# A change to a kernel

A Trainium2 kernel in raw Bass. Each change is traced through the code before it is run; then its result is given, and at the end why.

## The inputs

From the reference program:

~~~python
D_MODEL = 1024
BATCH = 1
SEQ = 1024
DEPTH = 1
DEC_BATCH = 8
DEC_SEQ = 4
PAST_LEN = 8192
PAGE_SIZE = 128
HEAD_DIM = 64
N_HEADS = 8
D_ATTN = N_HEADS * HEAD_DIM
D_CONV = D_MODEL - D_ATTN
CONV_WIDTH = 3
WINDOWS = (128, 512, 2048)
DILATIONS = (1, 4, 16)
MAX_WINDOW = max(WINDOWS)
Q_BLOCK = 128
D_IN = 3 * D_ATTN + 3 * D_CONV
D_FF = -(-8 * D_MODEL // (3 * 256)) * 256
RMS_EPS = 1e-6
ATTN_SCALE = HEAD_DIM ** -0.5
NEG_INF = -1e30
kernel_name = "hymba_longnet_shortconv_step"
_drawn_inputs = setup_inputs
def setup_inputs(seed: int = 0) -> dict:
    key = jax.random.key(seed)
    ks = jax.random.split(key, 16)
    f32 = jnp.float32
    n_buf = min(MAX_WINDOW, PAST_LEN)
    def nrm(k, shape, scale):
        return jax.random.normal(k, shape, f32) * scale
    return {
        'x_prompt': nrm(ks[0], (BATCH, SEQ, D_MODEL), 1.0),
        'x_sample': nrm(ks[1], (DEC_BATCH, DEC_SEQ, D_MODEL), 1.0),
        'state_attn_k': nrm(ks[2], (DEPTH, DEC_BATCH, n_buf, N_HEADS, HEAD_DIM), 1.0),
        'state_attn_v': nrm(ks[3], (DEPTH, DEC_BATCH, n_buf, N_HEADS, HEAD_DIM), 1.0),
        'state_conv': nrm(ks[4], (DEPTH, DEC_BATCH, CONV_WIDTH - 1, D_CONV), 1.0),
        'norm_mix_g': 1.0 + nrm(ks[5], (DEPTH, D_MODEL), 0.01),
        'w_in': nrm(ks[6], (DEPTH, D_MODEL, D_IN), D_MODEL ** -0.5),
        'w_conv': nrm(ks[7], (DEPTH, CONV_WIDTH, D_CONV), CONV_WIDTH ** -0.5),
        'w_out': nrm(ks[8], (DEPTH, D_ATTN + D_CONV, D_MODEL), (D_ATTN + D_CONV) ** -0.5),
        'norm_ffn_g': 1.0 + nrm(ks[9], (DEPTH, D_MODEL), 0.01),
        'w_gate': nrm(ks[10], (DEPTH, D_MODEL, D_FF), D_MODEL ** -0.5),
        'w_up': nrm(ks[11], (DEPTH, D_MODEL, D_FF), D_MODEL ** -0.5),
        'w_down': nrm(ks[12], (DEPTH, D_FF, D_MODEL), D_FF ** -0.5),
        'norm_final_g': 1.0 + nrm(ks[13], (D_MODEL,), 0.01),
    }
def setup_inputs(seed=0):
    import zlib
    import numpy as np
    out = dict(_drawn_inputs(seed))
    spreads = {}
    factors = {'norm_mix_g': 3.827,
     'norm_ffn_g': 39.864,
     'norm_final_g': 30.028,
     'state_attn_k': 2.942,
     'state_attn_v': 3.572}
    for name, (base, spread) in spreads.items():
        noise = np.random.default_rng([zlib.crc32(name.encode()), seed]).standard_normal(out[name].shape)
        drawn = base * np.exp(spread * noise) if base else spread * noise
        out[name] = __import__('jax').numpy.asarray(drawn.astype(out[name].dtype))
    for name, factor in factors.items():
        out[name] = (out[name] * factor).astype(out[name].dtype)
    return out
~~~

## The kernel

This version passes the check below. Parts that the changes do not touch are left out, as marked.

~~~python
from contextlib import ExitStack
import numpy as np
import concourse.bass as bass
from concourse import mybir
F32 = mybir.dt.float32
F32R = mybir.dt.float32r
I32 = mybir.dt.int32
I16 = mybir.dt.int16
ALU = mybir.AluOpType
ACT = mybir.ActivationFunctionType
AX = mybir.AxisListType
P = 128
D = 1024
KT = D // P
PROMPT = 1024
NB, NT = 8, 4
SAMP = NB * NT
TOK = PROMPT + SAMP
NC = 3
CH = TOK // NC
# ... lines 21 to 24 left out
GROUPS = FF // (2 * P)
EPS = 1e-6
# ... lines 27 to 33 left out
HALF = ROW // 2
QK_UNITS, V_UNITS, CONV_UNITS, OUT_UNITS, FFN_UNITS = 8, 4, 12, 8, 6 * GROUPS
# ... lines 36 to 39 left out
RING = 3
STAGE = 2
QK_JOBS = QK_UNITS * NC
VT = PROMPT // P + 1
V_JOBS = 2 * VT
CONV_JOBS = CONV_UNITS * NC
IN_JOBS = QK_JOBS + V_JOBS + CONV_JOBS
def f32(ap):
    return ap.bitcast(F32)
def build(nc, xT, w, gains, taps, conv_state, state_k, state_v, yT, kT, v_out, conv_tail):
    with ExitStack() as ctx:
        def sb(name, shape, dt=F32):
            return ctx.enter_context(nc.sbuf_tensor(name, shape, dt))
        def sem(name):
            return ctx.enter_context(nc.semaphore(name))
        with nc.sbuf_tensor("late", [P, 2, KT, TOK], F32) as late:
# ... lines 56 to 61 stand in the diff
        w_hi = sb("w_hi", [P, RING, 1024], F32R)
        w_lo = sb("w_lo", [P, RING, 1024], F32R)
        with nc.sbuf_tensor("v_buf", [P, 2, 2048], F32) as v_buf:
            pass
        pt_hi = sb("pt_hi", [P, KT, 256], F32R)
        pt_lo = sb("pt_lo", [P, KT, 256], F32R)
        out32 = sb("out32", [P, 4, CH])
# ... lines 69 to 71 left out
        ident = sb("ident", [P, P])
        ones = sb("ones", [P, P])
        g_sb = sb("g_sb", [P, 3, KT])
        taps_sb = sb("taps_sb", [P, 4, 3])
# ... lines 76 to 81 stand in the diff
        q_blk = sb("q_blk", [P, 4, NB, NT * HEADS])
        row_i, row_f = sb("row_i", [P, 4], I32), sb("row_f", [P, 4])
        slope_i = sb("slope_i", [P, 1], I32)
        slope_n = sb("slope_n", [P, 1])
        key_i, own_i = sb("key_i", [P, KEYS], I16), sb("own_i", [P, 2, SAMP], I16)
        col_i = sb("col_i", [P, 16], I32)
        s_neg, s_sum, s_rec = (sb(n, [P, 2]) for n in ("s_neg", "s_sum", "s_rec"))
        head_mask = sb("head_mask", [P, HEADS, HD])
        head_i = head_mask[:, :, :].bitcast(I32)
        sel_t = sb("sel_t", [P, 16])
# ... lines 92 to 97 stand in the diff
        sq6 = [sq[i // NC][:, CH * (i % NC):CH * (i % NC) + CH] for i in range(6)]
        last_hi, last_lo = (t[:, 0:4, :].rearrange("p k t -> p (k t)") for t in (pt_hi, pt_lo))
        silu = work[:, 2112:2112 + 2 * TOK].rearrange("p (f t) -> p f t", f=2)
        h_c, acc_c = work[:, 0:TOK], work[:, TOK:2 * TOK]
        u_c = work[:, 2 * TOK:2 * TOK + 2 + PROMPT + 6 * NB]
# ... lines 103 to 131 left out
        ps = ctx.enter_context(nc.psum_tensor("ps", [P, 8, 512], F32))
        q_d = nc.dram_tensor("q_d", [4, P, TOK], F32).ap()
        consts_in = sem("consts_in")
        x_in = [sem(f"x_in{k}") for k in range(KT)]
        w_in = [sem(f"w_in{i}") for i in range(STAGE)]
        rows_stored = [sem(f"rows_stored{i}") for i in range(OUT_RING)]
        k_ld, v_ld = [sem("k_ld0"), sem("k_ld1")], [sem("v_ld0"), sem("v_ld1")]
        qk_in, v_in = [sem("qk_in0"), sem("qk_in1")], [sem("v_in0"), sem("v_in1")]
        x2_in = [sem(f"x2_in{k}") for k in range(KT)]
        y_out = sem("y_out")
# ... lines 142 to 148 stand in the diff
        job_done = sem("job_done")
# ... lines 150 to 156 stand in the diff
        dve_chain = sem("dve_chain")
# ... lines 158 to 172 stand in the diff
            t, h, k0, nk = FILLS[f]
            if h == 2:
                return o_mixed[(t // 2 - 1) % 2], ps[:, 4 + f % 3, 0:256]
# ... lines 176 to 178 left out
        def _(sp):
            def unit(u, slot=None):
                if slot is not None or u >= STAGE:
                    sp.wait_ge(w_split, 2 * (u - STAGE) + 2)
                s = u % STAGE if slot is None else slot
                sp.dma_start(w_stage[:, s, :], w[u]).then_inc(w_in[s], 16)
# ... lines 185 to 192 left out
            def load_keys(m):
                b, hp = divmod(m, 4)
                if m >= 2:
                    sp.wait_ge(s_scored, m - 1)
                sp.dma_start(k_ring[m % 2][:, :, SAMP * (1 - b):SAMP * (1 - b) + KEYS],
                             state_k[hp, :, 4 * b:4 * b + 4, :]).then_inc(k_ld[m % 2], 16)
            def load_values(n):
                b, i = divmod(n, KBLK)
                if n >= 2:
                    sp.wait_ge(s_pv, n - 1)
                sp.dma_start(v_ring[n % 2], state_v[i, :, 4 * b:4 * b + 4, :]).then_inc(v_ld[n % 2], 16)
# ... lines 204 to 220 stand in the diff
                    unit(12)
                if tt == VT - 1:
                    unit(13 + vb)
# ... lines 224 to 226 left out
            sp.wait_ge(job_done, QK_JOBS + V_JOBS)
# ... lines 228 to 268 left out
            for g in (2, 3):
                unit(25 + g)
                sp.wait_ge(scored, KT * (g - 1))
                load_queries_keys(g)
                sp.wait_ge(pv_done, 4 * (g - 1))
                load_pair_values(g)
            sp.wait_ge(turned, fills_through(STEPS))
            for k in range(KT):
                sp.dma_start(res[:, k, :], xT[:, k, :]).then_inc(x2_in[k], 16)
            for u in range(OUT0 + 3 + STAGE, 37):
                unit(u)
            with sp.Fori(0, 10) as it:
                for s in range(6):
                    unit(6 * it + 37 + s, (37 + s) % STAGE)
# ... lines 283 to 289 stand in the diff
            sp.wait_ge(y_out, 16 * (NC * KT + 1))
        @block.gpsimd
        def _(pool):
            chain = Chain(pool, pool_chain)
            chain(pool.memset(ident[:, :], 0.0))
            pool.memset(ones[:, :], 1.0).then_inc(made, 1)
            chain(pool.affine_select(out=ident[:, :], in_=ident[:, :], compare_op=ALU.not_equal, fill=1.0,
                                     base=0, pattern=[[-1, P]], channel_multiplier=1))
            def split(u, slot, stage, arrived, released, hi=None, lo=None):
                pool.wait_ge(w_in[stage], arrived)
                if released is not None:
                    pool.wait_ge(job_done, released)
# ... lines 302 to 316 left out
            pool.iota(own_i[:, :, :], pattern=[[16, 2], [-1, SAMP]], base=0, channel_multiplier=0)
            pool.iota(key_i[:, 0:KEYS - PAST + FAR], pattern=[[-16, FAR // 16], [-1, NT]], base=PAST, channel_multiplier=0)
            pool.iota(key_i[:, KEYS - PAST + FAR:], pattern=[[-1, PAST - FAR]], base=PAST - FAR, channel_multiplier=0)
            pool.iota(age_i[:, :], pattern=[[-1, 1024]], base=896, channel_multiplier=1).then_inc(made, 1)
# ... lines 321 to 331 stand in the diff
            for u in range(3, OUT0 + 1):
                straight(u)
# ... lines 334 to 392 left out
        def _(pe):
            def unit_ready(u):
                pe.wait_ge(w_split, 2 * u + 2)
            def three_pass(out, unit_slot, k, wcols, rhs_hi, rhs_lo, first, last):
                w = (last_hi, last_lo) if unit_slot is None else (w_hi[:, unit_slot], w_lo[:, unit_slot])
                hi, lo = w[0][:, wcols], w[1][:, wcols]
                pe.matmul(out, hi, rhs_hi, start=first, stop=False)
                pe.matmul(out, hi, rhs_lo, start=False, stop=False)
                return pe.matmul(out, lo, rhs_hi, start=False, stop=last)
            def tile_job(bank, c, slot):
                for k in range(KT):
                    mm = three_pass(ps[:, bank, 0:CH], slot, k, slice(P * k, P * k + P),
# ... lines 405 to 424 stand in the diff
                pe.wait_ge(own_put, m + 1)
                pe.wait_ge(k_ld[m % 2], 16 * (m // 2 + 1))
                if m == 4:
                    pe.wait_ge(s_copied, 3)
                for half in range(2):
                    for j in range(4):
                        mm = pe.matmul(ps[32 * j:32 * j + 32, half, 0:HALF], q_blk[:, hp, 4 * b + j, :],
                                       k_ring[m % 2][:, j, HALF * half:HALF * half + HALF], start=(hp == 0), stop=(hp == 3))
                mm.then_inc(s_scored, 1)
            def sample_turn(b):
                first, own = SAMP * (1 - b), KEYS * b
                pe.wait_ge(s_exped, b + 1)
                for i in range(KBLK):
                    mm = pe.transpose(ps[:, i // 4, P * (i % 4):P * (i % 4) + P],
# ... lines 439 to 448 left out
            def sample_values(n):
                b, i = divmod(n, KBLK)
                pe.wait_ge(v_ld[n % 2], 16 * (n // 2 + 1))
                for j in range(4):
                    mm = pe.matmul(ps[32 * j:32 * j + 32, 2, :], s_turn[:, i, 32 * j:32 * j + 32], v_ring[n % 2][:, j, :],
                                   start=False, stop=(i == KBLK - 1))
                mm.then_inc(s_pv, 1)
            def sample_channels(b):
                pe.wait_ge(s_weighed, b + 1)
                for n in range(4):
                    mm = pe.matmul(ps[:, 2, 16 * n:16 * n + 16], o_b[:, P * n:P * n + P], sel_t[:, :],
                                   start=True, stop=True)
                mm.then_inc(s_chan, 1)
            for i in range(V_JOBS):
                j, vb, tt = QK_JOBS + i, i // VT, i % VT
                m = P if tt < VT - 1 else SAMP
# ... lines 465 to 471 stand in the diff
                    wc = slice(256 * (k % 4), 256 * (k % 4) + 256)
                    out = ps[0:m, IN_BANK + i % 6, 0:256]
                    pe.matmul(out, act_hi[:, k, tk], hi[:, wc], start=(k == 0), stop=False)
                    pe.matmul(out, act_hi[:, k, tk], lo[:, wc], start=False, stop=False)
                    mm = pe.matmul(out, act_lo[:, k, tk], hi[:, wc], start=False, stop=(k == KT - 1))
                mm.then_inc(job_done, 1)
                if i in SCORES_BEHIND:
                    sample_scores(SCORES_BEHIND.index(i))
            def scores(t):
# ... lines 481 to 491 left out
                for half in range(1 if n <= 512 else 2):
                    width = min(n - 512 * half, 512)
                    for h in range(2):
                        r = slice(HD * h, HD * h + HD)
                        mm = pe.matmul(ps[:, 2 * h + half, 0:width], st_q[g % 2][r, P * i:P * i + P],
                                       st_k[g % 2][r, 512 * half:512 * half + width], start=True, stop=True)
                mm.then_inc(scored, 1)
            def turn(t):
                for f in range(fills_through(t - 1), fills_through(t)):
# ... lines 501 to 514 left out
                    for k in range(nk):
                        mm = pe.transpose(ps[:, 4 + f % 3, P * k:P * k + P],
                                          prow(t, h)[:, P * (k0 + k):P * (k0 + k) + P], ident[:, :])
                    mm.then_inc(turned, 1)
            def values(u, part):
# ... lines 520 to 528 left out
                for k in range(half * part, half * part + half):
                    qs = slice(P, 256) if k == i else slice(0, 256)
                    for h in range(2):
                        r = slice(HD * h, HD * h + HD)
                        mm = pe.matmul(ps[r, 7, qs], st_v[g % 2][:, k, r], p_turn[h][u % 2][:, k, qs],
# ... lines 534 to 536 left out
            def out_job(j):
# ... lines 538 to 546 left out
                for i, k in enumerate((4, 5, 6, 7, 0, 1, 2, 3)):
# ... lines 548 to 550 left out
                    mm = three_pass(ps[:, j % 6, 0:CH], (OUT0 + n) % RING, k, slice(P * k, P * k + P),
                                    hi[:, k % 4, cols(c)], lo[:, k % 4, cols(c)], i == 0, i == KT - 1)
# ... lines 553 to 559 stand in the diff
            for cj in range(CONV_JOBS):
                n, c = divmod(cj, NC)
                if c == 0:
                    unit_ready(CONV0 + n)
                conv_bank_free(cj - CONV_RING)
                tile_job(conv_bank(cj), c, n % RING)
# ... lines 566 to 572 stand in the diff
                for m in range(4):
                    if cj == LATE_SCORES_BEHIND[m]:
                        sample_scores(4 + m)
                if cj == 16:
# ... lines 577 to 608 left out
            def sum_of_squares(which, c):
                pe.wait_ge((h_ss, last_ss)[which], chunk_end(which, c))
                if which == 0 and c == 2:
                    pe.wait_ge(mean_sq, NC + 1)
                bank = 6 + c % 2 if which == 0 else c
                pe.matmul(ps[:, bank, 0:CH], ones[:, :], ssum[:, cols(c)], start=True, stop=True).then_inc(ss_all, 1)
# ... lines 615 to 617 left out
                    sum_of_squares(0, SUMS_BEHIND.index(j))
            def gate_up(it, g, first=False):
# ... lines 620 to 626 stand in the diff
                        tile_job(3 * (n % 2) + c, c, None if n == 3 else (FFN0 + n) % RING)
                        if i == 0:
# ... lines 629 to 641 left out
            def down(it, g, last=False):
# ... lines 643 to 649 left out
                for i in range(NC * KT):
# ... lines 651 to 656 left out
                    for f in range(2):
# ... lines 658 to 663 left out
                        mm = pe.matmul(out, lo, x_hi, start=False, stop=(f == 1))
# ... lines 665 to 676 left out
        def _(act):
            def copy(out, in_):
# ... lines 679 to 714 stand in the diff
                               accum_out=s_sum[:, b:b + 1]).then_inc(s_exped, 1)
            def sample_turned(b):
                act.wait_ge(s_turned, b + 1)
                if b:
                    act.wait_ge(s_pv, KBLK)
# ... lines 720 to 748 stand in the diff
                act.activation(prow(t, h), prow(t, h), ACT.Exp, scale=-1.0, bias=row_neg[:, x:x + 1],
                               accum_out=row_sum[:, x:x + 1]).then_inc(exped, 1)
# ... lines 751 to 779 left out
            def square(which, j):
                n, c = H_ORDERS[which][j]
                act.wait_ge(h_done, NC * KT * which + j + 1)
                if j >= 6:
                    act.wait_ge((h_ss, last_ss)[which], j - 5)
                act.activation(sq6[j % 6], res[:, n, cols(c)], ACT.Square).then_inc(h_sq, 1)
            def first_silu():
                for i, (f, c) in enumerate(FIRST_GATES):
                    act.wait_ge(job_done, OUT_JOB0 + 24 + FIRST_JOBS.index((f, c)) + 1)
                    yield act.activation(silu[:, f, cols(c)], ps[:, 3 * f + c, 0:CH], ACT.Silu).then_inc(silu_done, 1)
            first_silus = first_silu()
            for j in range(NC * KT):
                square(0, j)
# ... lines 793 to 809 stand in the diff
                    for _ in first_silus:
                        pass
                for i in range(0 if first else 6):
                    f, c = divmod(i, NC)
                    act.wait_ge(job_done, job + i + 1)
                    act.wait_ge(hid_lo, 12 * it + 6 * (g - 1) + i + 1)
                    act.activation(silu[:, f, cols(c)], ps[:, 3 * f + c, 0:CH], ACT.Silu).then_inc(silu_done, 1)
# ... lines 817 to 832 left out
        def _(dve):
# ... lines 834 to 870 left out
            def table_steps():
                yield from key_steps()
                yield from count_steps(count8, age_i[:, :], age_i[:, :], work[:, 2048:2560].bitcast(I16),
# ... lines 874 to 884 stand in the diff
                    chain(dve.reciprocal(rstd[:, cols(c)], rstd[:, cols(c)]))
                dve.scalar_tensor_tensor(dst, res[:, k, cols(c)], g_sb[:, which, k:k + 1], rstd[:, cols(c)],
                                         ALU.mult, ALU.mult).then_inc(y_done, 1)
# ... lines 888 to 915 stand in the diff
                b, hp = divmod(m, 4)
                if m >= 2:
# ... lines 918 to 925 stand in the diff
                    if n == 0:
                        dve.wait_ge(q_zeroed, 1)
                    if n < 4:
                        for hh in range(2):
                            r = slice(HD * hh, HD * hh + HD)
                            dve.tensor_copy(q_blk[r, n, :, :].rearrange("p b (t h) -> p b t h", t=NT)[:, :, :, 2 * n + hh],
# ... lines 932 to 938 stand in the diff
                    put_own(1)
                if j - QK_JOBS in SCORES_BEHIND:
# ... lines 941 to 947 stand in the diff
                    for c in range(OUT_RING):
                        dve.wait_ge(rows_stored[c], 16 * ROWS_STORED[c])
                else:
                    dve.wait_ge(s_turned, b)
                dve.tensor_tensor_reduce(
                    s_row.rearrange("p (a n) -> p a n", a=2), ps[:, 0:2, 0:HALF],
                    key_bias[:, SAMP * b:SAMP * b + ROW].rearrange("p (a n) -> p a n", a=2), -HD ** -0.5, 3e38,
                    ALU.add, ALU.min, s_neg[:, b:b + 1]).then_inc(s_biased, 1)
            def sample_weighed(b):
# ... lines 957 to 959 left out
                dve.scalar_tensor_tensor(o_b, ps[:, 2, :], s_rec[:, b:b + 1],
                                         head_mask[:, :, :].rearrange("p h d -> p (h d)"), ALU.mult,
                                         ALU.mult).then_inc(s_weighed, 1)
            def sample_kept(b):
                dve.wait_ge(s_chan, b + 1)
# ... lines 965 to 970 stand in the diff
                    dve.wait_ge(h_copied, NC * p + c + 1)
                    gate = ps[:, conv_bank(cj), 0:CH]
                    if c < NC - 1:
                        dve.tensor_tensor(u_c[:, 2 + CH * c:2 + CH * c + CH], gate, h_c[:, cols(c)],
                                          ALU.mult).then_inc(c_used, 1)
                    else:
                        n = CH - SAMP
                        chain(dve.tensor_tensor(u_c[:, 2 + CH * c:2 + PROMPT], gate[:, 0:n], h_c[:, CH * c:PROMPT], ALU.mult))
                        dve.tensor_tensor(u_s[:, :, 2:6], gate[:, n:CH].rearrange("p (b t) -> p b t", b=NB),
                                          h_c[:, PROMPT:].rearrange("p (b t) -> p b t", b=NB),
                                          ALU.mult).then_inc(c_used, 1)
                chain(dve.tensor_copy(u_s[:, :, 0:2], cst_sb[:, p, :, :]))
                dve.wait_ge(c_used, NC * p + NC)
            def conv_taps(p):
# ... lines 985 to 987 left out
                for k in range(3):
                    w_k = taps_sb[:, p, k:k + 1]
                    for acc, u in ((acc_c[:, 0:PROMPT], u_c[:, k:k + PROMPT]), (acc_s, u_s[:, :, k:k + NT])):
                        if k == 0:
# ... lines 992 to 997 stand in the diff
            def conv_out(p, c):
                cj = 9 * p + 2 * NC + c
                dve.wait_ge(job_done, QK_JOBS + V_JOBS + cj + 1)
                dve.tensor_tensor(acc_c[:, cols(c)], ps[:, conv_bank(cj), 0:CH], acc_c[:, cols(c)],
                                  ALU.mult).then_inc(b_used, 1)
# ... lines 1003 to 1146 left out
class Chain:
    def __init__(self, eng, sem):
        self.eng, self.sem, self.base, self.n = eng, sem, 0, 0
    def __call__(self, ins):
        ins.then_inc(self.sem, 1)
        self.n += 1
        self.eng.wait_ge(self.sem, self.base + self.n)
    def loop(self, it, per, turns):
        self.base, self.per, self.turns = it * per, per, turns
        return self.n
# ... lines 1157 to 1163 stand in the diff
FIRST_GATES = [(f, c) for c in range(NC) for f in range(2)]
FIRST_JOBS = [(n, c) for c in range(NC) for n in range(4)]
H_ORDERS = [OUT_ORDER, LAST_ORDER]
CONV_RING = 5
OUT_RING = 4
IN_BANK = 2
# ... lines 1170 to 1173 left out
VALUES_BEHIND = [3, 5, 7, 9, 10, 11, 13]
LATE_VALUES_BEHIND = [19, 20, 21, 22, 23, 25, 26]
# ... lines 1176 to 1182 stand in the diff
    return max(j for j, (n, cc) in enumerate(H_ORDERS[which]) if cc == c) + 1
def jobs_through(u):
    if u < QK_UNITS:
# ... lines 1186 to 1202 left out
def conv_bank(cj):
    return 3 + cj % CONV_RING
def kept_through(j):
    return sum((2 if n < 4 else 1) for n, c in QK_ORDER[:j + 1] if c == NC - 1)
# ... lines 1207 to 1223 left out
    by = 1 if FILLS[f][2] else 0
    return by, sum(1 for g in FILLS[:f + 1] if (1 if g[2] else 0) == by)
# ... lines 1226 to 1286 left out
~~~

## The check

Each version is built for the chip and then run in the instruction-level simulator with its race detector on. The run must end, and the outputs must be finite and agree with the reference within bounds. A version can fail by a data race, a semaphore race, a deadlock, NaN or inf, wrong values, a read of memory that it has not written, or a refusal by the build. The simulator fills memory that was never written with NaN and refuses most reads of bytes that still belong to an earlier tile.

## Change 1, to the kernel above

~~~diff
--- before.py
+++ after.py
@@ -56,6 +56,8 @@
             pass
         act_hi = sb("act_hi", [P, KT, TOK], F32R)
         act_lo = sb("act_lo", [P, KT, TOK], F32R)
+        with nc.sbuf_tensor("early", [P, 2, 4, TOK], F32) as early:
+            pass
         pair_hi = sb("pair_hi", [P, 4, TOK], F32R)
         pair_lo = sb("pair_lo", [P, 4, TOK], F32R)
         w_stage = sb("w_stage", [P, STAGE, 1024])
@@ -76,6 +78,7 @@
         cst_sb = sb("cst_sb", [P, 4, NB, 2])
         tail_sb = sb("tail_sb", [P, 4, 18])
         gate_cell = sb("gate_cell", [P, 2])
+        r_col = sb("r_col", [P, VT])
         row_neg, row_sum, row_rec = (sb(n, [P, 8]) for n in ("row_neg", "row_sum", "row_rec"))
         k_s = sb("k_s", [P, 4, SAMP])
         v_s = sb("v_s", [SAMP, DA])
@@ -92,6 +95,7 @@
         o_s = sb("o_s", [P, 4, SAMP])
         resid = sb("resid", [P, KT * TOK])
         res = resid[:, :].rearrange("p (k t) -> p k t", k=KT)
+        r_in, r_in2 = early[:, 0, 3, :], early[:, 1, 3, :]
         rstd = work[:, 0:TOK]
         ssum = work[:, TOK:2 * TOK]
         sq = [work[:, 2112:2112 + TOK], work[:, 3168:3168 + TOK]]
@@ -142,7 +146,8 @@
         made = sem("made")
         w_split = sem("w_split")
         pool_chain = sem("pool_chain")
-        pool_lo = sem("pool_lo")
+        raw_hi, raw_lo, sq_added = sem("raw_hi"), sem("raw_lo"), sem("sq_added")
+        cols_summed, col_mean, col_root, col_rec = (sem(n) for n in ("cols_summed", "col_mean", "col_root", "col_rec"))
         spread, last_ss = sem("spread"), sem("last_ss")
         conv_lo, q_zeroed = sem("conv_lo"), sem("q_zeroed")
         ss_done, ss_all = sem("ss_done"), sem("ss_all")
@@ -150,7 +155,7 @@
         s_scored, s_turned, s_pv, s_chan = sem("s_scored"), sem("s_turned"), sem("s_pv"), sem("s_chan")
         scored, turned, pv_done = sem("scored"), sem("turned"), sem("pv_done")
         sq_done, root, hi_done = sem("sq_done"), sem("root"), sem("hi_done")
-        job_copied, h_copied, conv_hi = sem("job_copied"), sem("h_copied"), sem("conv_hi")
+        row_copied, val_copied, h_copied, conv_hi = sem("row_copied"), sem("val_copied"), sem("h_copied"), sem("conv_hi")
         s_exped, s_copied = sem("s_exped"), sem("s_copied")
         exped, act_copied, mix_hi, v_kept = sem("exped"), sem("act_copied"), sem("mix_hi"), sem("v_kept")
         h_sq, silu_done, hid_hi = sem("h_sq"), sem("silu_done"), sem("hid_hi")
@@ -158,15 +163,14 @@
         mean_sq, y_done, lo_done = sem("mean_sq"), sem("y_done"), sem("lo_done")
         kept, own_put = sem("kept"), sem("own_put")
         c_used, b_used, tail_done = sem("c_used"), sem("b_used"), sem("tail_done")
-        tables_done = sem("tables_done")
         s_biased, s_weighed, s_kept, s_mixed = sem("s_biased"), sem("s_weighed"), sem("s_kept"), sem("s_mixed")
         biased, rec_done = sem("biased"), sem("rec_done")
         dve_copied, mixed, mix_lo = sem("dve_copied"), sem("mixed"), sem("mix_lo")
         h_done, h_ss = sem("h_done"), sem("h_ss")
         hidden, hid_lo, added = sem("hidden"), sem("hid_lo"), sem("added")
         block = ctx.enter_context(nc.Block())
-        def norm_slot(which, i):
-            return sq6[i % 6] if which == 0 else out32[:, 2 + i % 2, :]
+        def norm_slot(i):
+            return out32[:, 2 + i % 2, :]
         def cols(c):
             return slice(CH * c, CH * (c + 1))
         def fill_tiles(f):
@@ -204,17 +208,18 @@
             for u in range(QK_UNITS):
                 for j in range(NC * u, NC * u + NC):
                     n, c = QK_ORDER[j]
-                    sp.wait_ge(job_copied, j + 1)
+                    sp.wait_ge(row_copied, j + 1)
                     sp.dma_start((q_d[n] if n < 4 else kT[n - 4])[:, cols(c)],
                                  out32[:, j % OUT_RING, :]).then_inc(rows_stored[j % OUT_RING], 16)
                 unit(u + 4)
                 if u in FIRST_KEYS_BEHIND:
-                    sp.wait_ge(y_done, NC * KT)
+                    sp.wait_ge(raw_lo, KT)
+                    sp.wait_ge(sq_done, KT)
                     load_keys(FIRST_KEYS_BEHIND.index(u))
             for i in range(V_JOBS):
                 j, vb, tt = QK_JOBS + i, i // VT, i % VT
                 m = P if tt < VT - 1 else SAMP
-                sp.wait_ge(job_copied, j + 1)
+                sp.wait_ge(val_copied, i + 1)
                 sp.dma_start(v_out[tt * P:tt * P + m, 256 * vb:256 * vb + 256],
                              out32[0:m, j % OUT_RING, 0:256]).then_inc(rows_stored[j % OUT_RING], 16)
                 if i == 6:
@@ -283,7 +288,7 @@
             unit(97)
             for i in range(NC * KT):
                 c, k = divmod(i, KT)
-                sp.wait_ge(y_done, 2 * NC * KT + i + 1)
+                sp.wait_ge(y_done, NC * KT + i + 1)
                 sp.dma_start(yT[:, k, cols(c)], res[:, k, cols(c)]).then_inc(y_out, 16)
             sp.wait_ge(tail_done, 4)
             sp.dma_start(conv_tail, tail_sb[:, :, :]).then_inc(y_out, 16)
@@ -321,11 +326,6 @@
             pool.memset(q_blk[:, :, :, :], 0.0).then_inc(q_zeroed, 1)
             straight(1)
             straight(2)
-            for i in range(1, NC * KT, 2):
-                c, k = divmod(i, KT)
-                pool.wait_ge(hi_done, i + 1)
-                pool.tensor_tensor(act_lo[:, k, cols(c)], norm_slot(0, i), f32(act_hi[:, k, cols(c)]),
-                                   ALU.subtract).then_inc(pool_lo, 1)
             def conv_low(p):
                 pool.wait_ge(conv_hi, p + 1)
                 pool.tensor_tensor(pair_lo[:, p, :], acc_c, f32(pair_hi[:, p, :]), ALU.subtract).then_inc(conv_lo, 1)
@@ -405,20 +405,38 @@
                                     act_hi[:, k, cols(c)], act_lo[:, k, cols(c)], k == 0, k == KT - 1)
                 mm.then_inc(job_done, 1)
             pe.wait_ge(made, 1)
+            unit_ready(0)
             for k in range(KT):
-                pe.wait_ge(sq_done, k + 1)
+                pe.wait_ge(raw_lo, k + 1)
                 for c in range(NC):
-                    mm = pe.matmul(ps[:, c, 0:CH], ones[:, :], sq[k % 2][:, cols(c)], start=(k == 0), stop=(k == KT - 1))
-                mm.then_inc(ss_done, 1)
-            pe.wait_ge(mean_sq, NC)
-            for j, (n, c) in enumerate(QK_ORDER):
+                    mm = three_pass(ps[:, IN_BANK + c, 0:CH], 0, k, slice(P * k, P * k + P),
+                                    act_hi[:, k, cols(c)], act_lo[:, k, cols(c)], k == 0, k == KT - 1)
+                    if k == KT - 1:
+                        mm.then_inc(job_done, 1)
+            def first_sum(c):
+                if c < 2:
+                    pe.wait_ge(sq_added, KT - 1)
+                else:
+                    pe.wait_ge(mean_sq, 1)
+                pe.matmul(ps[:, c % 2, 0:CH], ones[:, :], ssum[:, cols(c)], start=True, stop=True).then_inc(ss_done, 1)
+            def column_sums():
+                pe.wait_ge(mean_sq, 2)
+                for tt in range(VT):
+                    m = P if tt < VT - 1 else SAMP
+                    mm = pe.matmul(ps[0:m, 1, tt:tt + 1], ssum[:, P * tt:P * tt + m], ones[:, 0:1], start=True, stop=True)
+                mm.then_inc(cols_summed, 1)
+            for j in range(NC, QK_JOBS):
+                n, c = QK_ORDER[j]
                 unit_ready(n)
-                if n == 0:
-                    pe.wait_ge(lo_done, KT // 2 * (c + 1))
-                    pe.wait_ge(pool_lo, KT // 2 * (c + 1))
                 if j >= 6:
-                    pe.wait_ge(job_copied, j - 5)
+                    pe.wait_ge(row_copied, j - 5)
                 tile_job(IN_BANK + j % 6, c, n % RING)
+                if j == 3:
+                    first_sum(0)
+                    first_sum(1)
+                if j == 4:
+                    first_sum(2)
+                    column_sums()
             def sample_scores(m):
                 b, hp = divmod(m, 4)
                 pe.wait_ge(kept, 12)
@@ -465,7 +483,10 @@
                 tk = slice(P * tt, P * tt + m)
                 if tt == 0:
                     unit_ready(QK_UNITS + 2 * vb + 1)
-                pe.wait_ge(job_copied, j - 5)
+                if i < 6:
+                    pe.wait_ge(row_copied, j - 5)
+                else:
+                    pe.wait_ge(val_copied, i - 5)
                 for k in range(KT):
                     u = QK_UNITS + 2 * vb + k // 4
                     hi, lo = (last_hi, last_lo) if u == CONV0 - 1 else (w_hi[:, u % RING], w_lo[:, u % RING])
@@ -553,7 +574,7 @@
                 mm.then_inc(job_done, 1)
             def conv_bank_free(cj):
                 if cj < 0:
-                    pe.wait_ge(job_copied, QK_JOBS + 12 + conv_bank(cj) - IN_BANK + 1)
+                    pe.wait_ge(val_copied, 12 + conv_bank(cj) - IN_BANK + 1)
                     return
                 p, r = divmod(cj, 9)
                 pe.wait_ge((h_copied, c_used, b_used)[r // NC], NC * p + r % NC + 1)
@@ -566,7 +587,7 @@
                 if cj == 1:
                     sample_turn(0)
                 if cj == 3:
-                    pe.wait_ge(job_copied, QK_JOBS + V_JOBS)
+                    pe.wait_ge(val_copied, V_JOBS)
                     sample_own_values(0)
                 if cj in VALUES_BEHIND:
                     sample_values(VALUES_BEHIND.index(cj))
@@ -620,7 +641,7 @@
                 if first:
                     for i, (n, c) in enumerate(FIRST_JOBS):
                         if n == 0:
-                            pe.wait_ge(lo_done, LOWS + KT * (c + 1))
+                            pe.wait_ge(lo_done, KT * (c + 1))
                         if n >= 2:
                             pe.wait_ge(silu_done, FIRST_GATES.index((n - 2, c)) + 1)
                         unit_ready(FFN0 + n)
@@ -679,36 +700,46 @@
                 return act.activation(out, in_, ACT.Copy)
             def take_root(which, c):
                 act.wait_ge(mean_sq, NC * which + c + 1)
-                act.activation(rstd[:, cols(c)], rstd[:, cols(c)], ACT.Sqrt).then_inc(root, 1)
-            def normal_hi(which, c, ks=range(KT)):
+                r = rstd if which else r_in
+                act.activation(r[:, cols(c)], r[:, cols(c)], ACT.Sqrt).then_inc(root, 1)
+            def normal_hi(c, ks=range(KT)):
                 for k in ks:
                     i = KT * c + k
-                    act.wait_ge(y_done, NC * KT * which + i + 1)
-                    copy(act_hi[:, k, cols(c)], norm_slot(which, i)).then_inc(hi_done, 1)
+                    act.wait_ge(y_done, i + 1)
+                    copy(act_hi[:, k, cols(c)], norm_slot(i)).then_inc(hi_done, 1)
+            def raw_high(k):
+                act.wait_ge(x_in[k], 16)
+                act.activation(act_hi[:, k, :], res[:, k, :], ACT.Copy, scale=g_sb[:, 0, k:k + 1]).then_inc(raw_hi, 1)
+            def raw_square(k):
+                if k >= 3:
+                    act.wait_ge(sq_added, k - 2)
+                act.activation(sq[k % 2] if k else ssum, res[:, k, :], ACT.Square).then_inc(sq_done, 1)
+            act.wait_ge(consts_in, 48)
             for k in range(KT):
-                act.wait_ge(x_in[k], 16)
-                if k >= 2:
-                    act.wait_ge(ss_done, k - 1)
-                act.activation(sq[k % 2], res[:, k, :], ACT.Square).then_inc(sq_done, 1)
+                raw_high(k)
+                if k % 2:
+                    raw_square(k // 2)
+            for k in range(KT // 2, KT):
+                raw_square(k)
             for c in range(NC):
                 take_root(0, c)
-            for c in range(NC):
-                normal_hi(0, c)
-            for j in range(QK_JOBS + V_JOBS):
+            act.wait_ge(col_mean, 1)
+            act.activation(r_col[:, :], r_col[:, :], ACT.Sqrt).then_inc(col_root, 1)
+            act.wait_ge(col_rec, 1)
+            for j in range(QK_JOBS, QK_JOBS + V_JOBS):
                 act.wait_ge(job_done, j + 1)
-                if j >= OUT_RING:
-                    act.wait_ge(rows_stored[j % OUT_RING], 16 * (j // OUT_RING))
-                    if kept_through(j - OUT_RING):
-                        act.wait_ge(kept, kept_through(j - OUT_RING))
-                if j < QK_JOBS:
-                    copy(out32[:, j % OUT_RING, :], ps[:, IN_BANK + j % 6, 0:CH]).then_inc(job_copied, 1)
-                else:
-                    i = j - QK_JOBS
-                    vb, tt = divmod(i, VT)
-                    m = P if tt < VT - 1 else SAMP
-                    if tt == VT - 1:
-                        copy(v_s[:, 256 * vb:256 * vb + 256], ps[0:m, IN_BANK + i % 6, 0:256]).then_inc(v_kept, 1)
-                    copy(out32[0:m, j % OUT_RING, 0:256], ps[0:m, IN_BANK + i % 6, 0:256]).then_inc(job_copied, 1)
+                act.wait_ge(rows_stored[j % OUT_RING], 16 * (j // OUT_RING))
+                if j - OUT_RING < QK_JOBS:
+                    act.wait_ge(kept, kept_through(j - OUT_RING))
+                i = j - QK_JOBS
+                vb, tt = divmod(i, VT)
+                m = P if tt < VT - 1 else SAMP
+                r = r_col[0:m, tt:tt + 1]
+                if tt == VT - 1:
+                    act.activation(v_s[:, 256 * vb:256 * vb + 256], ps[0:m, IN_BANK + i % 6, 0:256], ACT.Copy,
+                                   scale=r).then_inc(v_kept, 1)
+                act.activation(out32[0:m, j % OUT_RING, 0:256], ps[0:m, IN_BANK + i % 6, 0:256], ACT.Copy,
+                               scale=r).then_inc(val_copied, 1)
             def sample_exp(b):
                 act.wait_ge(s_biased, b + 1)
                 act.activation(s_row, s_row, ACT.Exp, scale=-1.0, bias=s_neg[:, b:b + 1],
@@ -720,29 +751,16 @@
                 copy(s_turn[:, 0:4, :], ps[:, 0, :].rearrange("p (i r) -> p i r", i=4)).then_inc(s_copied, 1)
                 copy(s_turn[:, 4:7, :], ps[:, 1, 0:384].rearrange("p (i r) -> p i r", i=3)).then_inc(s_copied, 1)
                 copy(s_turn[0:SAMP, 7, :], ps[0:SAMP, 1, 384:512]).then_inc(s_copied, 1)
-            def conv_gates(p):
-                if p:
-                    act.wait_ge(c_used, NC * p)
-                else:
-                    act.wait_ge(tables_done, 1)
-                for c in range(NC):
-                    cj = 9 * p + c
-                    act.wait_ge(job_done, QK_JOBS + V_JOBS + cj + 1)
-                    copy(h_c[:, cols(c)], ps[:, conv_bank(cj), 0:CH]).then_inc(h_copied, 1)
             def conv_high(p):
                 act.wait_ge(b_used, NC * p + NC)
                 copy(pair_hi[:, p, :], acc_c).then_inc(conv_hi, 1)
             sample_exp(0)
-            conv_gates(0)
             sample_turned(0)
             conv_high(0)
-            conv_gates(1)
             sample_exp(1)
             sample_turned(1)
             conv_high(1)
-            conv_gates(2)
             conv_high(2)
-            conv_gates(3)
             def exponential(t, h):
                 x = 2 * (t % 4) + h
                 act.wait_ge(biased, 2 * t + h + 1)
@@ -793,17 +811,17 @@
                 if j in SUMS_BEHIND:
                     take_root(1, SUMS_BEHIND.index(j))
                 if j == SUMS_BEHIND[0]:
-                    normal_hi(1, 0)
+                    normal_hi(0)
             next(first_silus)
-            normal_hi(1, 1, range(0, 2))
+            normal_hi(1, range(0, 2))
             next(first_silus)
-            normal_hi(1, 1, range(2, 8))
+            normal_hi(1, range(2, 8))
             take_root(1, 2)
-            normal_hi(1, 2, range(0, 3))
+            normal_hi(2, range(0, 3))
             next(first_silus)
-            normal_hi(1, 2, range(3, 6))
+            normal_hi(2, range(3, 6))
             next(first_silus)
-            normal_hi(1, 2, range(6, 8))
+            normal_hi(2, range(6, 8))
             def gates(it, g, first=False):
                 job = 72 * it + FFN_JOB0 + 36 * g
                 if first:
@@ -874,11 +892,11 @@
                                        work[:, 0:1024], work[:, 1024:2048], 8.0)
             def mean_square(which, c):
                 if which == 0:
-                    dve.wait_ge(ss_done, KT)
+                    dve.wait_ge(ss_done, c + 1)
                 else:
                     dve.wait_ge(ss_all, NC * (which - 1) + c + 1)
-                bank = 6 + c % 2 if which == 1 else c
-                dve.tensor_scalar(rstd[:, cols(c)], ps[:, bank, 0:CH], 1.0 / D, EPS, ALU.mult, ALU.add).then_inc(mean_sq, 1)
+                bank = (c % 2, 6 + c % 2, c)[which]
+                dve.tensor_scalar((rstd if which else r_in)[:, cols(c)], ps[:, bank, 0:CH], 1.0 / D, EPS, ALU.mult, ALU.add).then_inc(mean_sq, 1)
             def normal(which, c, k, dst):
                 if k == 0:
                     dve.wait_ge(root, NC * which + c + 1)
@@ -888,28 +906,45 @@
             def norm(which, c):
                 def low(i):
                     k = i % KT
-                    if which == 0 and k % 2:
-                        return
-                    dve.wait_ge(hi_done, NC * KT * which + i + 1)
-                    dve.tensor_tensor(act_lo[:, k, cols(c)], norm_slot(which, i), f32(act_hi[:, k, cols(c)]),
+                    dve.wait_ge(hi_done, i + 1)
+                    dve.tensor_tensor(act_lo[:, k, cols(c)], norm_slot(i), f32(act_hi[:, k, cols(c)]),
                                       ALU.subtract).then_inc(lo_done, 1)
                 for k in range(KT):
                     i = KT * c + k
-                    if which == 0 and i >= 6:
-                        dve.wait_ge((lo_done, pool_lo)[k % 2], i // 2 - 2)
-                    elif which and i >= 2:
-                        dve.wait_ge(lo_done, LOWS + i - 1)
-                    normal(which, c, k, norm_slot(which, i))
+                    if i >= 2:
+                        dve.wait_ge(lo_done, i - 1)
+                    normal(which, c, k, norm_slot(i))
                     if k >= 1:
                         low(i - 1)
                 low(KT * c + KT - 1)
+            def raw_low(k):
+                dve.wait_ge(raw_hi, k + 1)
+                dve.scalar_tensor_tensor(act_lo[:, k, :], res[:, k, :], g_sb[:, 0, k:k + 1], f32(act_hi[:, k, :]),
+                                         ALU.mult, ALU.subtract).then_inc(raw_lo, 1)
+            def add_square(k):
+                dve.wait_ge(sq_done, k + 1)
+                if k >= 2:
+                    dve.wait_ge(sq_added, k - 1)
+                dve.tensor_tensor(ssum, ssum, sq[k % 2], ALU.add).then_inc(sq_added, 1)
+            def first_rstd(c):
+                dve.wait_ge(root, c + 1)
+                chain(dve.reciprocal(r_in[:, cols(c)], r_in[:, cols(c)]))
+            def column_rstd():
+                dve.wait_ge(col_root, 1)
+                dve.reciprocal(r_col[:, :], r_col[:, :]).then_inc(col_rec, 1)
+                chain(dve.tensor_tensor(r_in2, r_in, r_in, ALU.mult))
             dve.wait_ge(consts_in, 48)
-            for c in range(NC):
-                mean_square(0, c)
-            for c in range(NC):
-                norm(0, c)
+            chain(dve.memset(r_col[:, :], 1.0))
+            for k in range(KT):
+                raw_low(k)
+                if k % 2 and k >= 3:
+                    add_square(k // 2)
+            for k in range(KT // 2, KT):
+                add_square(k)
+            mean_square(0, 0)
+            mean_square(0, 1)
+            first_rstd(0)
             dve.wait_ge(made, 2)
-            dve.wait_ge(pool_lo, LOWS)
             row_constants()
             tables = table_steps()
             def put_own(m):
@@ -918,8 +953,30 @@
                     dve.wait_ge(s_scored, m - 1)
                 dve.tensor_copy(k_ring[m % 2][:, :, KEYS * b:KEYS * b + SAMP],
                                 k_s[:, hp, :].unsqueeze(1).broadcast_to([P, 4, SAMP])).then_inc(own_put, 1)
+            def row_out(j):
+                dve.wait_ge(job_done, j + 1)
+                if j >= OUT_RING:
+                    dve.wait_ge(rows_stored[j % OUT_RING], 16 * (j // OUT_RING))
+                dve.tensor_tensor(out32[:, j % OUT_RING, :], ps[:, IN_BANK + j % 6, 0:CH], r_in[:, cols(QK_ORDER[j][1])],
+                                  ALU.mult).then_inc(row_copied, 1)
+            row_out(0)
+            mean_square(0, 2)
+            dve.wait_ge(cols_summed, 1)
+            dve.tensor_scalar(r_col[:, 0:VT - 1], ps[:, 1, 0:VT - 1], 1.0 / D, EPS, ALU.mult, ALU.add)
+            dve.tensor_scalar(r_col[0:SAMP, VT - 1:VT], ps[0:SAMP, 1, VT - 1:VT], 1.0 / D, EPS, ALU.mult, ALU.add
+                              ).then_inc(col_mean, 1)
+            first_rstd(1)
+            row_out(1)
+            first_rstd(2)
+            row_out(2)
+            column_rstd()
             for j in range(QK_JOBS + V_JOBS):
-                dve.wait_ge(job_copied, j + 1)
+                if NC <= j < QK_JOBS:
+                    row_out(j)
+                if j < QK_JOBS:
+                    dve.wait_ge(row_copied, j + 1)
+                else:
+                    dve.wait_ge(val_copied, j - QK_JOBS + 1)
                 src = out32[:, j % OUT_RING, :]
                 if j < QK_JOBS and QK_ORDER[j][1] == NC - 1:
                     n = QK_ORDER[j][0]
@@ -932,7 +989,8 @@
                                             src[r, CH - SAMP:CH].rearrange("p (b t) -> p b t", b=NB)).then_inc(kept, 1)
                     else:
                         dve.tensor_copy(k_s[:, n - 4, :], src[:, CH - SAMP:CH]).then_inc(kept, 1)
-                next(tables, None)
+                if j >= NC:
+                    next(tables, None)
                 if j == QK_JOBS - 1:
                     dve.wait_ge(kept, 12)
                     put_own(0)
@@ -941,7 +999,7 @@
                     put_own(SCORES_BEHIND.index(j - QK_JOBS) + 2)
             for _ in tables:
                 pass
-            dve.memset(u_c[:, 0:2], 0.0).then_inc(tables_done, 1)
+            chain(dve.memset(u_c[:, 0:2], 0.0))
             def sample_biased(b):
                 dve.wait_ge(s_scored, 4 * b + 4)
                 if b == 0:
@@ -965,6 +1023,11 @@
                 dve.tensor_copy(o_s[:, :, 16 * b:16 * b + 16],
                                 ps[:, 2, 0:64].rearrange("p (n t) -> p n t", n=4)).then_inc(s_kept, 1)
             def conv_gated(p):
+                for c in range(NC):
+                    cj = 9 * p + c
+                    dve.wait_ge(job_done, QK_JOBS + V_JOBS + cj + 1)
+                    dve.tensor_tensor(h_c[:, cols(c)], ps[:, conv_bank(cj), 0:CH], r_in2[:, cols(c)],
+                                      ALU.mult).then_inc(h_copied, 1)
                 for c in range(NC):
                     cj = 9 * p + NC + c
                     dve.wait_ge(job_done, QK_JOBS + V_JOBS + cj + 1)
@@ -992,6 +1055,7 @@
                             chain(dve.tensor_scalar(acc, u, w_k, None, ALU.mult))
                         else:
                             chain(dve.scalar_tensor_tensor(acc, u, w_k, acc, ALU.mult, ALU.add))
+                chain(dve.tensor_tensor(acc_c, acc_c, r_in, ALU.mult))
                 chain(dve.tensor_copy(tail_sb[:, p, 0:2], u_c[:, PROMPT:PROMPT + 2]))
                 dve.tensor_copy(tail_sb[:, p, 2:18].rearrange("p (b t) -> p b t", b=NB), u_s[:, :, 4:6]
                                 ).then_inc(tail_done, 1)
@@ -1157,7 +1221,7 @@
     def end(self, start):
         assert self.n - start == self.per, (self.n - start, self.per)
         self.base, self.n = 0, start + self.per * self.turns
-QK_ORDER = [(n, c) for c in range(NC) for n in (0, 1)] + [(n, c) for n in range(2, QK_UNITS) for c in range(NC)]
+QK_ORDER = [(n, c) for n in range(QK_UNITS) for c in range(NC)]
 OUT_ORDER = [(n, c) for c in range(NC) for n in (0, 1)] + [(n, c) for n in range(2, OUT_UNITS - 3) for c in range(NC)] + [
     (n, c) for c in range(NC) for n in range(OUT_UNITS - 3, OUT_UNITS)]
 LAST_ORDER = [(n, c) for c in range(NC) for n in range(KT)]
@@ -1176,7 +1240,6 @@
 OUT_JOB0 = IN_JOBS
 FFN_JOB0 = OUT_JOB0 + 24 + 12 - 36
 LAST_JOB0 = OUT_JOB0 + 24 + 12 + 36 * (GROUPS - 1)
-LOWS = NC * KT // 2
 SUMS_BEHIND = [18, 22]
 LAST_SUMS_BEHIND = [11, 19]
 def chunk_end(which, c):
~~~

### Trace

1. Hunks in order.
 - `early` [P,2,4,TOK] is opened and closed before `pair_hi`/`pair_lo`. New `r_col` [P,9]; `r_in`, `r_in2` are slices of `early`.
 - Semaphores: `pool_lo`, `job_copied`, `tables_done` go. `raw_hi`, `raw_lo`, `sq_added`, `cols_summed`, `col_mean`, `col_root`, `col_rec`, `row_copied`, `val_copied` come.
 - `norm_slot` loses `which`.
 - SP: stores wait `row_copied`/`val_copied`; first keys wait `raw_lo`, `sq_done`; `yT` waits `y_done` 24 lower.
 - Pool: odd low halves removed.
 - PE: unit 0 runs k-outer on banks 2-4; sums go to banks 0/1; V, conv and FFN waits are renamed or shifted.
 - ACT: raw high halves, squares, roots, scaled V copies; `conv_gates` removed.
 - DVE: raw low halves, square sums, `row_out`, column rstd, `h_c` scaled by `r_in2`, `acc_c` by `r_in`.
 - `QK_ORDER` becomes n-major; `LOWS` is removed.

2. Algebra. Is deferring the norm exact? `act_hi + act_lo` carries x·g, and `ssum` carries x² without g. Each projection of a token then needs one factor r. Q/K rows take `r_in` by column; V rows take `r_col` by partition. Conv: `h_c = h·r²`, times raw c gives (hr)(cr), so `u_c` and the tail are right. The b product takes raw b times `acc_c·r_in`. Exact up to rounding.

3. Storage. `early` is 2·4·1056·4 = 33792 bytes per partition, the size of `pair_hi` plus `pair_lo`. So `r_in` is `pair_hi[:,3,:]` and `r_in2` is `pair_lo[:,3,:]`. Is either overwritten while live? `conv_high(0..2)` writes slots 0-2. Slot 3 is written by `copy(pair_hi[:, p, :], acc_c)` after `act.wait_ge(b_used, NC * p + NC)`, 12 for p=3. The DVE increments that in `conv_out(3)`, after the chained `acc_c·r_in` and after the last `h_copied` wait. Pool's `pair_lo[:,3,:]` waits `conv_hi` 4, later still. Closed. `r_col` adds 36 bytes before any padding; the total cannot be formed.

4. Squares. ACT puts square 0 in `ssum`, 1 in `sq[1]`, 2 in `sq[0]`. Square 3 waits `sq_added` 1, which releases `sq[1]`; square 7 waits 5. DVE adds 1, 2, 3 after raw_low 3, 5, 7, then 4..7, giving `sq_added` = 7 = KT-1, what `first_sum(0)` wants. Could they lock? ACT's square 3 follows raw_high(7); add 1 needs raw_hi 4 and sq_done 2, both earlier. Square 4 waits add 2, which needs raw_hi 6. `add_square(k)` for k≥2 waits `sq_added` k-1, so the read of `ssum` sees the previous sum.

5. First matmuls. `pe.wait_ge(raw_lo, k + 1)` follows raw_hi through DVE's own wait. Both ACT and DVE wait `consts_in` 48 before `g_sb`. Banks 2, 3, 4 have separate groups, so interleaving k clears no other group's bits. Three increments of `job_done` match jobs 0-2 of the new `QK_ORDER`. j=3,4,5 take banks 5,6,7; j=6 takes bank 2 after `row_copied` 1; j=23 takes bank 7 after 18. The last reader is job j-6, so j-5 is right.

6. Sums. Banks 0 and 1 get chunks 0 and 1; bank 0 is reused by chunk 2 after `mean_sq` 1, bank 1 by the column sums after `mean_sq` 2. DVE issues `mean_square(0,0)`, `(0,1)`, `first_rstd(0)` (root 1), `row_out(0)`, `mean_square(0,2)` (`ss_done` 3), then `cols_summed`. Cycle? PE reaches `column_sums` after jobs 3 and 4, which need weights only; ACT roots 0..2 need `mean_sq` 1..3, then `col_mean`. DVE's `first_rstd(2)` needs root 3, given before ACT waits `col_mean`. `column_rstd` then releases ACT by `col_rec`. No cycle.

7. `r_col`. The two `tensor_scalar` writes share one increment on the second. Can ACT see the first unfinished? They write disjoint cells, so there is no read between them. The Trainium skill describes ScalarE/VectorE queues as strict FIFO and says the next VectorE op does not start until the pipe empties, but warns that this drain is not a data-visibility fence. That warning concerns a dependent read with no semaphore; here the increment fires on completion of the later instruction. The printed Pool iotas likewise put one `made` increment after several writes, though that is no VectorE proof. A small remainder of doubt stays. Rows 32-127 of column 8 hold 1.0 from the chained memset, so the full-tile Sqrt and reciprocal read written, finite data.

8. `work` reuse. Table scratch covers words 0-2047, overlapping `ssum` at 1056-2111. Steps run only for `j >= NC`, after DVE passed `cols_summed`, which PE posts after all sums. The removed `pool_lo` wait protected Pool's readers, which are gone. `row_constants` is left out; whether it touches `ssum` cannot be seen.

9. `out32`. DVE `row_out(4)` waits `rows_stored[0]` 16; j=23 waits slot 3 at 80, five earlier stores. ACT at j=24 waits slot 0 at 96, six stores (0,4,...,20), plus `kept_through(20)`. At j=27 it waits kept 12. The kept copies wait `row_copied` j+1 before reading, so the same-engine read is guarded. V jobs: i<6 wait `row_copied` 19..24; i=6 waits `val_copied` 1, i=17 waits 12.

10. Keys. `load_keys` formerly waited for all normalised reads of x. Do the new waits cover every reader of `res`? The readers are raw_high (behind raw_lo), raw_low and raw_square; `raw_lo` 8 and `sq_done` 8 cover them.

11. Shifted totals. `root` and `mean_sq` still get 3 from phase 0, so `NC * which` stands. `y_done`, `hi_done` start at 0 for norm 1; `i + 1`, `lo_done` `KT*(c+1)` and the final `NC*KT + i + 1` match.

12. Conv. Does moving `h_c` to DVE deadlock PE? cj=5 waits `h_copied` 1, from job 0; cj=14 waits `h_copied` 4, needing job 9; cj=35 waits `c_used` 12, from job 30. DVE asks for h jobs then c jobs in PE order. Values behind cj=13 need only `b_used` 3 (cj 8), so a weighing of half 0 before `conv_gated(1)` would be met. The DVE call order and `LATE_SCORES_BEHIND` are left out; biasing half 1 before `conv_gated(1)` would matter only with a score behind cj≥14. `h_c` rewrite follows `c_used` of the previous pair. First conv bank 3 waits `val_copied` 14, V job 13, bank 3. Closed as printed.

13. Operands. `row_out` has one PSUM input and one SBUF input. Column sums write [m,1] in one bank, well within a matmul. ACTIVATE takes [P,1] scales per the Trainium skill. `early` is used after its scope closes, in the pattern of `late`.

14. Forecast. No printed line gives a fault. The riskiest new access is `r_in` living in `pair_hi[:,3,:]`, closed by `act.wait_ge(b_used, NC * p + NC)`. Remaining doubts are the unseen DVE conv order, `row_constants`, and possible leftover uses of removed names. The version is expected to pass.

Verdict before the run: it passes the check (chance of passing: 79 in 100).

### Result

The version passed the check. It also gave the right result on a Trainium2 chip.

## Why change 1 passed

A near version failed with a semaphore race:

~~~text
SemaphoreRace: Activation (I-10278) increments semaphore 159:job_copied from 24 to 25 and is not ordered after SP (I-132)'s wait for it >= 22, which can be met by DVE (I-11319) (incremented it to 22) and also by this update: on hardware the wait may pass after either.
~~~

From that version to this one (the hunks that bear on the fault; 4 others are left out):

~~~diff
--- before.py
+++ after.py
@@ -156,5 +156,5 @@
         scored, turned, pv_done = sem("scored"), sem("turned"), sem("pv_done")
         sq_done, root, hi_done = sem("sq_done"), sem("root"), sem("hi_done")
-        job_copied, h_copied, conv_hi = sem("job_copied"), sem("h_copied"), sem("conv_hi")
+        row_copied, val_copied, h_copied, conv_hi = sem("row_copied"), sem("val_copied"), sem("h_copied"), sem("conv_hi")
         s_exped, s_copied = sem("s_exped"), sem("s_copied")
         exped, act_copied, mix_hi, v_kept = sem("exped"), sem("act_copied"), sem("mix_hi"), sem("v_kept")
@@ -209,5 +209,5 @@
                 for j in range(NC * u, NC * u + NC):
                     n, c = QK_ORDER[j]
-                    sp.wait_ge(job_copied, j + 1)
+                    sp.wait_ge(row_copied, j + 1)
                     sp.dma_start((q_d[n] if n < 4 else kT[n - 4])[:, cols(c)],
                                  out32[:, j % OUT_RING, :]).then_inc(rows_stored[j % OUT_RING], 16)
@@ -220,5 +220,5 @@
                 j, vb, tt = QK_JOBS + i, i // VT, i % VT
                 m = P if tt < VT - 1 else SAMP
-                sp.wait_ge(job_copied, j + 1)
+                sp.wait_ge(val_copied, i + 1)
                 sp.dma_start(v_out[tt * P:tt * P + m, 256 * vb:256 * vb + 256],
                              out32[0:m, j % OUT_RING, 0:256]).then_inc(rows_stored[j % OUT_RING], 16)
@@ -484,5 +484,8 @@
                 if tt == 0:
                     unit_ready(QK_UNITS + 2 * vb + 1)
-                pe.wait_ge(job_copied, j - 5)
+                if i < 6:
+                    pe.wait_ge(row_copied, j - 5)
+                else:
+                    pe.wait_ge(val_copied, i - 5)
                 for k in range(KT):
                     u = QK_UNITS + 2 * vb + k // 4
@@ -737,5 +740,5 @@
                                    scale=r).then_inc(v_kept, 1)
                 act.activation(out32[0:m, j % OUT_RING, 0:256], ps[0:m, IN_BANK + i % 6, 0:256], ACT.Copy,
-                               scale=r).then_inc(job_copied, 1)
+                               scale=r).then_inc(val_copied, 1)
             def sample_exp(b):
                 act.wait_ge(s_biased, b + 1)
@@ -956,5 +959,5 @@
                     dve.wait_ge(rows_stored[j % OUT_RING], 16 * (j // OUT_RING))
                 dve.tensor_tensor(out32[:, j % OUT_RING, :], ps[:, IN_BANK + j % 6, 0:CH], r_in[:, cols(QK_ORDER[j][1])],
-                                  ALU.mult).then_inc(job_copied, 1)
+                                  ALU.mult).then_inc(row_copied, 1)
             row_out(0)
             mean_square(0, 2)
~~~

The easiest break was the copy counter. The change moves the 24 Q/K copies to the DVE and leaves the 18 V copies on ACT. The near version let both increment `job_copied`. SP stores row j=21 behind a wait for 22. ACT's first V copy, j=24, waits for `job_done` 25, `rows_stored[0]` 96 and kept 11. The 96 comes from six stores, the last of row 20; none of these waits follows SP's wait for row 21 or the DVE's increment to 22. PE's V job 0 needed only count 19. The message names exactly this: ACT's 24 to 25 is not ordered after SP's wait for >= 22, which the DVE's increment or ACT's could meet. Had ACT come early, row 21 could have been stored before it was written (not run).

Here `ALU.mult).then_inc(row_copied, 1)` stands only on the DVE and `scale=r).then_inc(val_copied, 1)` only on ACT. `sp.wait_ge(row_copied, j + 1)` can therefore be met only by row copies, and `sp.wait_ge(val_copied, i + 1)` only by value copies. PE's V jobs likewise wait 19 to 24 on rows, then 1 to 12 on values. The fault, one wait that can also be met by an increment ordered neither after it nor after the increments it counts, is the one in the message. In the kernel before the change ACT made every copy, so one engine's order protected `job_copied`.

The trace in hindsight. Steps 5 and 9 counted the waits on both new semaphores correctly, but no step asked why there are two, or which engines increment each; the main risk was closed only by its numbers. Step 12 is false in "cj=35 waits `c_used` 12, from job 30": job 30 gives p=3, r=3, so the wait is 3*3 + 0 + 1 = 10. Step 8 is false in "Table scratch covers words 0-2047": `work[:, 2048:2560]` is printed too, so it reaches at least word 2559, also over the start of `sq[0]`; the `cols_summed` wait still precedes it. The clean run settles, for the simulator, step 7's paired writes and the unseen `row_constants`, DVE conv order and `LATE_SCORES_BEHIND`; the correct chip result shows one good outcome, no ordering proof.

To carry over. When a change moves part of a job stream to another engine, list which engines increment each completion semaphore, and for every wait near the handover check that the second engine's first increment is ordered after it or after the increments it counts, or goes to its own semaphore.
